# A change to a kernel

A Trainium2 kernel in raw Bass. Each change is traced through the code before it is run; then its result is given, and at the end why.

## The inputs

From the reference program:

~~~python
D_MODEL = 1024
BATCH = 1
SEQ = 1024
DEPTH = 1
HEAD_DIM = 64
N_SWA_HEADS = 8
N_SWA_KV = 2
WINDOW = 128
BLOCK = 128
N_DSA_HEADS = 4
N_IDX_HEADS = 4
IDX_DIM = 64
TOPK_MAX = 256
N_MEM_HEADS = 4
MEM_LEN = 256
N_BRANCH = 3
D_FF = 4 * D_MODEL
ROPE_THETA = 10000.0
EPS = 1e-6
SWA_WIDTH = N_SWA_HEADS * HEAD_DIM
SWA_KV_WIDTH = N_SWA_KV * HEAD_DIM
DSA_WIDTH = N_DSA_HEADS * HEAD_DIM
MEM_WIDTH = N_MEM_HEADS * HEAD_DIM
IN_SPLITS = (SWA_WIDTH, SWA_KV_WIDTH, SWA_KV_WIDTH,
             DSA_WIDTH, HEAD_DIM, HEAD_DIM,
             N_IDX_HEADS * IDX_DIM, IDX_DIM, N_IDX_HEADS,
             MEM_WIDTH, N_BRANCH * D_MODEL)
D_IN = sum(IN_SPLITS)
D_MIX = D_MODEL
D_MLSTM = D_MIX // 2
D_POOL = D_MIX - D_MLSTM
N_MLSTM_HEADS = 4
HEAD_DIM_2 = D_MLSTM // N_MLSTM_HEADS
POOL_WINDOWS = (2, 4, 8, 16)
N_POOL_GROUPS = len(POOL_WINDOWS)
POOL_GROUP_DIM = D_POOL // N_POOL_GROUPS
N_DIRS = 2
N_GATE_COLS = N_DIRS * 2 * N_MLSTM_HEADS
D_FF_2 = 4 * D_MODEL
CHUNK = 128
def setup_inputs(seed=0):
    out = dict(first_inputs(seed))
    for name, value in second_inputs(seed + 1).items():
        if name != "x":
            out[name + "_2"] = value
    return out
def setup_inputs(seed=0):
    import zlib
    import numpy as np
    out = dict(_drawn_inputs(seed))
    spreads = {}
    factors = {'g_mix': 5.251,
     'b_gate': 8.0,
     'sinks': 33.816,
     'g_mem': 8.0,
     'g_mlp': 2.777,
     'b_igate_2': 41.58,
     'g_head_2': 5.01}
    for name, (base, spread) in spreads.items():
        noise = np.random.default_rng([zlib.crc32(name.encode()), seed]).standard_normal(out[name].shape)
        drawn = base * np.exp(spread * noise) if base else spread * noise
        out[name] = __import__('jax').numpy.asarray(drawn.astype(out[name].dtype))
    for name, factor in factors.items():
        out[name] = (out[name] * factor).astype(out[name].dtype)
    return out
~~~

## The kernel

This version passes the check below. Parts that the changes do not touch are left out, as marked.

~~~python
import numpy as np
import concourse.bass as bass
from concourse import mybir
from collections import namedtuple
from contextlib import ExitStack
def build(nc, a, out):
    f32, f32r, i32 = mybir.dt.float32, mybir.dt.float32r, mybir.dt.int32
    ALU = mybir.AluOpType
    ACT = mybir.ActivationFunctionType
    AX = mybir.AxisListType
    ds = bass.ds
    P = 128
    S, D = 1024, 1024
# ... lines 14 to 27 left out
    gates_d = nc.dram_tensor("gates_scratch", (3 * D, S), f32).ap()
# ... lines 29 to 36 left out
    yh_d = nc.dram_tensor("yb_hi_scratch", (512, S), f32).ap()
    yl_d = nc.dram_tensor("yb_lo_scratch", (512, S), f32).ap()
    ctx = ExitStack()
    with ctx:
        BASE = (nc.sbuf_base + 31) // 32 * 32
        def at(name, shape, dt, offset):
            return nc.alloc_sbuf_tensor_at(name, shape, dt, offset=BASE + offset)
        CH = 8 * 512 * 4
        W = [(at(f"w{i}_hi", [P, 8, 512], f32r, 2 * i * CH),
              at(f"w{i}_lo", [P, 8, 512], f32r, (2 * i + 1) * CH)) for i in range(2)]
        NRAW = 4
        RAW0 = 4 * CH
        raw = at("w_raw", [P, NRAW, 512], f32, RAW0)
        SLOT0 = RAW0 + NRAW * 2048
        SLOT = 32768
        s0, s1, s2, s3 = [SLOT0 + i * SLOT for i in range(4)]
        MISC = SLOT0 + 4 * SLOT
        nc.alloc_sbuf_tensor("arena", [P, MISC + 8000 + BASE - nc.sbuf_base], mybir.dt.uint8)
        def act_pair(name, o):
            return (at(name + "_hi", [P, 8, HALF], f32r, o), at(name + "_lo", [P, 8, HALF], f32r, o + SLOT // 2))
        mcur = [MISC]
        def misc(name, shape, dt=f32):
            n = 4
            for v in shape[1:]:
                n *= v
            t = at(name, shape, dt, mcur[0])
            mcur[0] += (n + 31) // 32 * 32
            assert mcur[0] <= MISC + 8000, name
            return t
        ident = misc("ident", [P, P])
        cols = misc("cols", [P, P])
        ss = misc("ss", [P, 10])
        rst = misc("rst", [P, 3, 10])
        posT = misc("posT", [P, NT])
        sink_in = misc("sink_in", [P, 8])
        sink = misc("sink", [P, 8])
        mx = misc("mx", [P, 2, 4])
        nm = misc("nm", [P, 2, 4])
# ... lines 75 to 80 stand in the diff
        cand = misc("cand", [P, 6], i32)
        cnt = misc("cnt", [P, 6])
        tie = misc("tie", [P, 6])
        drop = misc("drop", [P, 6], i32)
        izero = misc("izero", [P, 1], i32)
        zero = misc("zero", [P, 1])
        one = misc("one", [P, 1])
        amod = misc("amod", [P, 16])
        gbias = misc("gbias", [8, 2])
        mpc = misc("mpc", [8, 17])
        hss = misc("hss", [P, 3, 32])
        nd = misc("nd", [P, 2, 4])
        smask = misc("smask", [P, 256])
        rowv = misc("rowv", [P, D])
        c_gmix, c_gmem, c_bgate, c_gmlp, c_gmix2, c_gffn2, c_ghead, c_pool, c_c = \
            0, 8, 16, 40, 48, 56, 64, 68, 72
        c_ada = 80
        NV = 128
        hT = [act_pair("hT0", s0), act_pair("hT1", s1)]
        xin = at("xin", [P, NT, D], f32, s2)
        q_sT = at("q_sT", [P, 4, S], f32, s2)
        k_sT = at("k_sT", [P, 2, S], f32, s2 + 16384)
        q_mT = at("q_mT", [P, 2, 4, 512], f32, 2 * CH)[:, :, :, 256:512].rearrange("p c k q -> p (c k) q")
        q_iT = [at(f"q_iT{h}", [P, S], f32r, s2 + 4096 * h if h < 3 else s3 + 10240) for h in range(4)]
        k_iT = [at("k_iT_hi", [P, S], f32r, mcur[0] - 4096), at("k_iT_lo", [P, S], f32r, s3)]
        q_dT = at("q_dT", [P, 2, S], f32, s2 + 24576)
        v_s = at("v_s", [P, NT, P], f32, s3)
        k_dT = at("k_dT", [P, S], f32, s3 + 4096)
        v_d = at("v_d", [P, NT, HD], f32, s3 + 8192)
        k_mT = at("k_mT", [P, 2, MEM], f32, s3 + 10240)
        v_m = at("v_m", [P, 2, MEM], f32, s3 + 12288)
        cosT = at("cosT", [P, NT, HD], f32, s3 + 14336)
        sinT = at("sinT", [P, NT, HD], f32, s3 + 16384)
        t3 = s3 + 18432
        ra, rb, qr = [[at(f"rope_{n}{i}", [P, 512], f32, t3 + 7168 * i + 2048 * j) for i in range(2)]
                      for j, n in enumerate("abq")]
        kd = [at(f"rope_k{i}", [P, 256], f32, t3 + 7168 * i + 6144) for i in range(2)]
        pr = at("probs", [P, 3, 4, 256], f32, t3)
# ... lines 119 to 135 left out
        gearly = [at(f"gstage_early{i}", [P, 512], f32, t3 + 6144 + 2048 * i) for i in range(2)]
# ... lines 137 to 193 left out
        Nx = at("Nx", [P, 2, 4, P + 1], f32, s1 + 24864)
        kn = [at(f"kn{c}", [P, 512], f32, (s2 if c < 4 else s3 + 16384) + 2048 * (c % 4)) for c in range(8)]
        Ew = at("Ew", [P, 2, 512], f32, s3 + 24576)
        ROWV = mcur[0] - 4096
        anti = at("anti", [P, P], f32, ROWV)
        dmask = at("dmask", [P, 2, P], f32, s3 + 4608)
        qc = at("qcols", [P, 3, 8, 8], f32, ROWV + 512)
        bc = at("bcast", [P, 8, 17], f32, ROWV + 1280)
        ec = at("ecols", [P, 4, 8, 8], f32, ROWV + 1824)
        sg = at("sg", [P, 2, 512], f32, s1 + 16544)
        yv = at("yv", [P, 2, 512], f32, s1 + 20640)
        yT = [act_pair("yT0", s2), act_pair("yT1", s3)]
        bank = [ctx.enter_context(nc.psum_tensor(f"bank{i}", [P, 512], f32)) for i in range(8)]
        XB = bank[4:]
        bit_f = XB[3][:, 0:32]
        bit_i, keep = [XB[3][:, o:o + n].bitcast(i32) for o, n in ((32, 32), (64, 6))]
        def sem(name):
            return ctx.enter_context(nc.semaphore(name))
        w_in = [sem(f"w_in{i}") for i in range(NRAW)]
        w_hi, w_lo = sem("w_hi"), sem("w_lo")
        group_done, group_free = sem("group_done"), sem("group_free")
        vec_in, mem_in, mask_made, ident_made, ifr_made = [sem(n) for n in
            ("vec_in", "mem_in", "mask_made", "ident_made", "ifr_made")]
        x_in = [sem(f"x_in{i}") for i in range(4)]
        n_ss, n_v, n_sq, n_xn, n_tr, n_hi, n_lo = [sem("norm_" + n) for n in
            ("sums", "inv", "sqrt", "xn", "tr", "hi", "lo")]
        pos_f, cols_tr, cols_ok = sem("pos_f"), sem("cols_tr"), sem("cols_ok")
        tab_r, tab_s = sem("tab_r"), sem("tab_s")
        r_ab, r_q, r_tr, r_ev, qm_mm, qm_ev = [sem(n) for n in ("rope_ab", "rope_q", "rope_tr", "rope_ev", "qm_mm", "qm_ev")]
        at_sc, at_s, at_mx, at_ex, at_p, at_tr, at_pt, at_pv, at_oh, at_ol = [sem("at_" + n) for n in
            ("sc", "s", "mx", "ex", "p", "tr", "pt", "pv", "oh", "ol")]
        at_od = [sem("at_od0"), sem("at_od1")]
        tk_cand, tk_sign = sem("topk_candidate"), sem("topk_signs")
        chain = sem("chain")
        r_lo = sem("rope_lo")
        is_sc, is_r, is_s = sem("isc_scores"), sem("isc_relu"), sem("isc_sum")
        g_out = [sem("gate_out0"), sem("gate_out1")]
# ... lines 231 to 236 stand in the diff
        n_mod, n_mod2 = sem("norm_mod"), sem("norm_mod_odd")
        so_out = [sem("so_out0"), sem("so_out1")]
        wp_in, p_in, p_mix, p_mm, p_hi, p_lo, p_out = [sem("pool_" + n) for n in
            ("w", "in", "mix", "mm", "hi", "lo", "out")]
        gb_in, c_made, vx_one, l_g2, l_rev, l_tr, l_rows, l_e, l_l, l_mp, l_colt, l_colj, l_col, l_ec, l_ce = [
            sem("lstm_" + n) for n in ("gb", "const", "one", "g2", "rev", "tr", "rows", "e", "l", "mp", "colt", "colj",
                                       "col", "ec", "ce")]
        m_s, m_e, m_x, m_vw, m_sw, m_p1, m_p2, m_nf, m_h, m_p3, m_c = [sem("rec_" + n) for n in
            ("s", "e", "x", "vw", "sw", "p1", "p2", "nf", "h", "p3", "c")]
        m_nx, m_nd = sem("rec_nx"), sem("rec_nd")
        rows_out, eb_in = sem("rows_out"), [sem(f"eb_in{i}") for i in range(4)]
        k_tr, k_n = sem("keys_tr"), sem("keys_n")
        y_sq, y_v, y_rt, y_n, y_tr, y_v2, y_hi, y_lo = [sem("y_" + n) for n in
            ("sq", "v", "rt", "n", "tr", "v2", "hi", "lo")]
        yb_in, x2_in = [[sem(f"{n}{i}") for i in range(2)] for n in ("yb_in", "x2_in")]
        y_sg = [sem("y_sg0"), sem("y_sg1")]
        gt_x, mod_out = sem("gt_x"), sem("mod_out")
        out_done = sem("out_done")
        st_in, st_m, st_s, st_hi, st_lo = [sem("st_in0"), sem("st_in1")], sem("st_m"), sem("st_s"), sem("st_hi"), sem("st_lo")
        X_LOADS = 16
        lo_in, la_in, l_part = x_in, [sem(f"late_rest{i}") for i in range(3)], sem("local_part")
        xs_in, x_add = [sem("xs_in0"), sem("xs_in1")], sem("x_add")
        Late = namedtuple("Late", "sem base")
        u_in, ho_c, ho_s = [Late(xs_in[0], 80), Late(xs_in[1], 48)], [Late(s, 384) for s in g_out], [Late(s, 64) for s in st_in]
        a_in = [Late(la_in[0], 48), Late(la_in[1], 48), Late(la_in[2], 32), Late(o_in, 128)]
        b_in = [Late(s, 48) for s in x_in]
        xr_out, xr_in = Late(vec_in, 192), Late(mem_in, 16)
        w_s, wq_hi, wq_lo, made, c_add, c_rl, c_sq = [Late(s, 24) for s in (at_sc, at_s, at_mx, at_ex, at_pv, at_oh, at_ol)]
        sn = [Late(s, 24) for s in (at_p, at_tr, at_pt)]
        h_s, f_tr, h_f, h_hi, h_lo, ht_d, ht_p = [Late(s, 24) for s in (r_ab, r_q, r_tr, r_ev, is_sc, is_r, is_s)]
        a_hi, a_lo, b_hi, b_lo, b_s = [Late(s, 32) for s in (tk_cand, tk_sign, d_s, d_ex, d_p)]
        st_done, bk_done = Late(d_tr, 48), Late(d_pt, 48)
        ev, f_r, f_gt = Late(d_sc, 16), Late(d_pv, 16), Late(gt_x, 16)
        w1 = a["w_in"][0]
        def kpieces(w, col, width):
            return [w[k * P:(k + 1) * P, col:col + width] for k in range(8)]
        def wide(w, row, tiles=4):
# ... lines 274 to 277 left out
        GG, GP, GO = 28, 76, 124
        HELD = 40
        def gate_tile(n):
            return (n // 2, n % 2) if n < 40 else (20 + n % 4, (n - 40) // 4)
        def gate_bank(n):
            return 3 if n >= HELD else n % 4
        SLICES = [(n, k) for n in range(HELD, 48) for k in (0, 2, 4, 6)]
        AHEAD = (4, 8, 12, 16, 20, 22, 24, 28, 32)
        BEHIND = (6, 10, 14, 17, 20, 23, 26, 29, 32)
        GATE_AT = {0: 40, 1: 41, 2: 42, 3: 43, 4: 44, 6: 45, 7: 46, 8: 47}
# ... lines 288 to 296 left out
        gstage = [at(f"gstage{i}", [P, 512], f32, mcur[0] - 4096 + 2048 * i) for i in range(2)]
# ... lines 298 to 355 left out
        def sum_bank(p, j):
            return bank[(0 if p in CHAIN_X else 4) + j]
# ... lines 358 to 366 left out
        def _(sp):
# ... lines 368 to 374 left out
            for j in range(4):
# ... lines 376 to 378 left out
                for name, row, n in (("g_mix", c_gmix, 8), ("g_mem", c_gmem, 8), ("b_gate", c_bgate, 24),
# ... lines 380 to 404 left out
            sp.wait_ge(group_done, GG + 44)
# ... lines 406 to 411 left out
            for b in range(2):
                sp.wait_ge(g_out[b], 16 * 24)
            for n in range(8):
# ... lines 415 to 420 left out
                sp.dma_start(stage[n % 2][:, :, :], gates_d[:, 0:HALF]
                             .rearrange("(b k p) q -> p b k q", b=3, p=P)[:, :, n, :]).then_inc(st_in[n % 2], 16)
            sp.wait_ge(group_done, GP + 24)
            def local_gate(j):
                if j >= 4:
                    sp.wait_ge(l_part, j - 3)
                sp.dma_start(late[:, 2 + j % 4, :], gates_d[j * P:(j + 1) * P, HALF:S]).then_inc(lo_in[j % 4], 16)
            def other_gates(j):
# ... lines 429 to 432 left out
                sp.dma_start(late[:, 2 * (j % 3):2 * (j % 3) + 2, :], gates_d[:, HALF:S]
# ... lines 434 to 797 left out
        def _(act):
# ... lines 799 to 814 left out
            def norm_hi(n0, groups):
                for n, (dst, gain, w) in enumerate(groups):
                    act.wait_ge(n_tr, n0 + n + 1)
                    A_(dst, XB[(n0 + n) % 4][:, 0:w], ACT.Copy, scale=cols[:, gain:gain + 1]).then_inc(n_hi, 1)
# ... lines 819 to 829 left out
            for g in range(4):
                act.wait_ge(group_done, g + 1)
                A_(k_mT[:, g, :] if g < 2 else v_m[:, g - 2, :], bank[g % 4][:, 0:256], ACT.Copy).then_inc(group_free, 1)
            act.wait_ge(tab_r, 1)
            A_(sinT[:, :, 0:32], red[:, :, :], ACT.Sin).then_inc(tab_s, 1)
            A_(ang[:, :, :], red[:, :, :], ACT.Sin, scale=0.5).then_inc(tab_s, 1)
            def rope_evac(r, kind, t):
# ... lines 837 to 839 left out
                if kind == 0:
                    A_(q_sT[:, :, ts], x, ACT.Copy, scale=0.125).then_inc(r_ev, 1)
                elif kind == 1:
                    A_(k_sT[:, :, ts], x[:, 0:2, :], ACT.Copy)
                    A_(q_dT[:, :, ts], x[:, 2:4, :], ACT.Copy, scale=0.125).then_inc(r_ev, 1)
# ... lines 845 to 850 left out
            def att_exp(u):
# ... lines 852 to 854 left out
                for i in range(4):
                    A_(pr[:, u % 3, i, 0:nk], pr[:, u % 3, i, 0:nk], ACT.Exp, bias=nm[:, u % 2, i:i + 1],
                       accum_out=rs[:, u % 2, i:i + 1])
                if kind == "swa":
                    l = A_(es[:, u % 2, :], es[:, u % 2, :], ACT.Exp)
                else:
                    l = A_(es[:, u % 2, :], nm[:, u % 2, :], ACT.Copy, scale=0.0)
# ... lines 862 to 867 left out
                nkc = 1 if kind == "swa" and b == 0 else 2
                for kc in range(nkc):
                    l = A_(pt[u % 2][:, kc, :], XB[2 + kc][:, :], ACT.Copy)
                l.then_inc(at_pt, 1)
            def att_oh(u):
                act.wait_ge(at_pv, u + 1)
                if u >= 2:
                    act.wait_ge(at_od[u % 2], 32 * (u // 2))
                A_(oh[u % 2][:, :], bank[2 + u % 2][:, 0:256], ACT.Copy).then_inc(at_oh, 1)
            def attend(u0, u1):
                for u in range(u0, u1 + 2):
                    if u < u1:
                        att_exp(u)
                    if u0 <= u - 1 < u1:
                        att_pt(u - 1)
                    if u0 <= u - 2:
                        att_oh(u - 2)
                    if u1 == NSWA and u % 4 == 1 and u > 1:
                        n = u // 4 - 1
                        act.wait_ge(qm_mm, n + 1)
                        A_(q_mT[:, 4 * (n // 2) + 2 * (n % 2):4 * (n // 2) + 2 * (n % 2) + 2, :],
                           XB[n % 2][:, :].rearrange("p (k q) -> p k q", q=256), ACT.Copy, scale=0.125).then_inc(qm_ev, 1)
            for r in range(16):
                if r == 0:
                    split_hi(C_KVQ, 0, 4)
                if r == 8:
                    split_hi(C_QM, 1, 12)
                rope_evac(r, r // 8, r % 8)
            attend(0, NSWA)
            split_hi(C_IDX, 0, 20)
            attend(NSWA, NSWA + 8)
            for r in range(16, 24):
                rope_evac(r, 3, r % 8)
                split_hi(C_GATE, 1, None, [r - 16])
            A_(cact[:, :], cols[:, c_c:c_c + 8], ACT.Exp, scale=-1.0).then_inc(ada_e, 1)
            def gate_out(n):
                q, r, (f, h) = n // 8, n % 2, gate_tile(n)
                o = (gstage if 16 <= n < HELD else gearly)[r]
# ... lines 906 to 919 stand in the diff
                act.wait_ge(is_sc, u + 1)
                for j in range((n + 511) // 512):
                    x = XB[2 * (u % 2) + j][:, 0:min(512, n - 512 * j)]
                    l = A_(x, x, ACT.Relu)
                l.then_inc(is_r, 1)
                if u % 4 == 0 and u:
                    gate_out(u // 4 - 1)
            gate_out(5)
            def sign_counts(k):
                act.wait_ge(tk_cand, k + 1)
                for b in SHARED:
                    l = A_(signs[b % 2][:, :], isc[b][:, :], ACT.Sign, bias=cand[:, b - 2:b - 1].bitcast(f32), scale=-1.0,
                           accum_out=cnt[:, b - 2:b - 1])
                l.then_inc(tk_sign, 1)
            def negated(b):
                act.wait_ge(sel_done, b - 1)
                n = (b + 1) * P
                A_(isc[b][:, 0:n], isc[b][:, 0:n], ACT.Copy, scale=-BIG).then_inc(sel_neg, 1)
            def dsa_exp(u):
                b, h = DSA[u]
                n, c = (b + 1) * P, slice(u % 4, u % 4 + 1)
                act.wait_ge(d_mx, u // 2 + 1)
                A_(pd[u % 4][:, 0:n], pd[u % 4][:, 0:n], ACT.Exp, bias=nm[:, 0, c], accum_out=rs[:, 0, c]).then_inc(d_ex, 1)
            def dsa_pt(u):
                b, h = DSA[u]
                for j in range(b // 4 + 1):
                    i = SLOT_OF[u, j]
                    m = min(4, b + 1 - 4 * j)
                    act.wait_ge(d_tr, i + 1)
                    if i >= 6:
                        act.wait_ge(d_pv, SLOTS[i - 6][0] // 2 + 1)
                    A_(ptd[i % 6][:, 0:m * P], bank[turn_bank(i)][:, 0:m * P], ACT.Copy).then_inc(d_pt, 1)
            for k in range(32):
                sign_counts(k)
                for n in range(6 + 3 * k // 4, 6 + 3 * (k + 1) // 4):
                    gate_out(n)
            for n in range(30, HELD):
                gate_out(n)
                if n >= 34:
                    negated(n - 32)
            act.wait_ge(g_out[0], 16 * 20)
            act.wait_ge(g_out[1], 16 * 20)
            for v in range(18):
                if v < 16:
                    dsa_exp(2 * v)
                    dsa_exp(2 * v + 1)
                if 1 <= v < 17:
                    dsa_pt(2 * v - 2)
# ... lines 968 to 973 stand in the diff
                    b = (v - 3) // 2
                    if b % 4 == 0:
                        act.wait_ge(group_done, GP if b else GG + 44)
                    act.wait_ge(d_pv, 2 * b + 2)
                    A_(oT[b // 4][0][:, 4:6, (b % 4) * P:(b % 4 + 1) * P],
                       bank[2][:, 0:256].rearrange("p (c q) -> p c q", q=P), ACT.Copy).then_inc(d_oh, 1)
            for n in range(16):
                h, j = n // 8, n % 8
                if n == 8:
                    act.wait_ge(group_done, GP + 28)
                    split_hi(C_OUT, 1, None, range(4))
                    act.wait_ge(group_done, GP + 32)
                    split_hi(C_OUT, 1, None, range(4, 8))
                act.wait_ge(st_s, 2 * n + 2)
                A_(mT[h][0][:, j, :], late[:, 2 * (j % 3), :] if h else stage[n % 2][:, 0, :], ACT.Copy).then_inc(st_hi, 1)
            split_hi(C_OUT + 1, 0, GO)
            def unit_hi(k, p, u):
                if p in (1, 2, 4):
                    act.wait_ge(u_in[u % 2].sem, u_in[u % 2].base + 16 * (8 * k + u // 2 + 1))
                else:
                    act.wait_ge(w_s.sem, w_s.base + 64 * k + 4 * u + SUM_AT[p])
                if u:
                    act.wait_ge(made.sem, made.base + NP * k + AT[p, u - 1])
                A_(wq[p][0][:, :, :], unit_operand(p, u), ACT.Copy).then_inc(wq_hi.sem, 1)
            def first_unit_hi(k, used):
                act.wait_ge(group_done, used)
                for p, u in SEQ:
                    if u == 0:
                        unit_hi(k, p, 0)
            first_unit_hi(0, GO + 8)
            def row_sum(j, t, junk):
                act.wait_ge(n_ss, 10 + 4 * j + t % 4)
                A_(junk[:, :], xs[:, t, :], ACT.Square, accum_out=ss[:, t:t + 1]).then_inc(n_ss, 1)
            def roots(j, h):
                act.wait_ge(n_v, 3 + j)
                A_(rst[:, 0, 4 * h:4 * h + 4], rst[:, 1, 4 * h:4 * h + 4], ACT.Sqrt).then_inc(n_sq, 1)
            def stats(j, h, junk, ready):
# ... lines 1011 to 1014 left out
            def ff_setup(k):
                def full(n):
# ... lines 1017 to 1019 left out
                    if k:
                        l = A_(o, x, ACT.Identity, scale=amod[:, 8 + i:9 + i], bias=modc[:, 24 + i:25 + i])
                    else:
                        l = A_(o, x, ACT.Copy, scale=cols[:, c_gmlp + i:c_gmlp + i + 1])
# ... lines 1024 to 1041 left out
            def part_kept(k, u, i):
# ... lines 1043 to 1048 left out
                A_(snap_of(u, i), bank[u % 2][:, :], ACT.Copy).then_inc(sn[i].sem, 1)
            def squared(k, u, i):
                x = stage_of(u)[:, i, :]
                if i == T_A12:
# ... lines 1053 to 1056 left out
                    A_(x, bank[u % 2][:, :], ACT.Relu).then_inc(c_rl.sem, 1)
# ... lines 1058 to 1119 left out
            def norm_mod_hi(n0, m0, a0, b0, tiles):
                for n in tiles:
# ... lines 1122 to 1125 left out
                    else:
                        act.wait_ge(n_tr, n0 + n + 1)
                        A_(x, x, ACT.Identity, scale=amod[:, a0 + k:a0 + k + 1], bias=modc[:, b0 + k:b0 + k + 1])\
# ... lines 1129 to 1140 left out
            def value_out(t):
                g = V_AT[t]
                act.wait_ge(group_done, g + 1)
                A_(vx[:, t, :, 0:P], bank[g % 4][:, :].rearrange("p (h e) -> p h e", e=P), ACT.Copy).then_inc(group_free, 1)
            def gates_out(n):
                g = G_AT[n]
                act.wait_ge(group_done, g + 1)
                A_(grow[:, 256 * n:256 * n + 256], bank[g % 4][0:16, 0:256], ACT.Copy).then_inc(group_free, 1)
# ... lines 1149 to 1160 left out
            for n in range(8):
# ... lines 1162 to 1165 left out
                A_(ogst[n % 2][:, :], bank[n % 4][:, :], ACT.Sigmoid).then_inc(group_free, 1)
                act.wait_ge(group_free, g + 1)
                act.dma_start(so_d[(n // 2) * P:(n // 2 + 1) * P, (n % 2) * 512:(n % 2 + 1) * 512], ogst[n % 2][:, :])\
                    .then_inc(so_out[n % 2], 16)
                if n == 3:
                    act.wait_ge(l_rows, 1)
                    A_(rtmp0[:, :], rtmp0[:, :], ACT.Exp).then_inc(l_e, 1)
                    act.wait_ge(l_e, 1)
                    A_(rtmp0[:, :], rtmp0[:, :], ACT.Ln, bias=1.0).then_inc(l_l, 1)
            split_hi(C_K, 1, GU)
            def query_out(n):
                act.wait_ge(group_done, GQ + n + 1)
                A_(qhT[:, n // 2, (n % 2) * 512:(n % 2 + 1) * 512], bank[n % 4][:, :], ACT.Copy, scale=qscale)\
                    .then_inc(group_free, 1)
            act.wait_ge(vx_one, 1)
            for g in range(4):
                for h in range(2):
# ... lines 1183 to 1185 left out
                    A_(up[:, 8 + 512 * h:520 + 512 * h], bank[h][:, :], ACT.Copy).then_inc(group_free, 1)
                act.wait_ge(group_free, GU + 4 * g + 2)
# ... lines 1188 to 1194 left out
                for h in range(2):
                    act.wait_ge(group_done, GU + 4 * g + 2 + h + 1)
                    A_(khT[:, g, h * 512:(h + 1) * 512], bank[2 + h][:, :], ACT.Copy).then_inc(group_free, 1)
                if g == 0:
                    act.wait_ge(l_ce, 1)
                    A_(ec[:, :, :, :], ec[:, :, :, :], ACT.Exp).then_inc(l_ec, 1)
                for h in range(2):
# ... lines 1202 to 1209 left out
                    A_(x, x, ACT.Copy, scale=cols[:, c_pool + g:c_pool + g + 1]).then_inc(p_hi, 1)
# ... lines 1211 to 1219 left out
            def weights(m):
                s_, d = MU[m]
                act.wait_ge(m_e, m + 1)
                for h in range(4):
                    x = Ew[:, d, h * P:(h + 1) * P]
                    l = A_(x, x, ACT.Exp, bias=qc[:, 0, s_, 4 * d + h:4 * d + h + 1])
# ... lines 1226 to 1236 left out
            def first_sum(m):
# ... lines 1238 to 1240 left out
                for h in range(4):
                    l = A_(hsum[c // 4][:, c % 4, h * P:(h + 1) * P], Nx[:, d, h, 0:P], ACT.Copy, scale=nd[:, d, h:h + 1])
                l.then_inc(m_h, 1)
            weights(0)
            for m, (s_, d) in enumerate(MU):
# ... lines 1246 to 1250 left out
                for j in range(2):
                    l = A_(Nx[:, d, 2 * j:2 * j + 2, :], bank[2 + j][:, 0:258].rearrange("p (h e) -> p h e", h=2), ACT.Copy)
# ... lines 1253 to 1270 left out
            for t in range(4, 8):
                A_(xs[:, t, :], xs[:, t, :], ACT.Copy, scale=rst[:, 0, t:t + 1]).then_inc(n_mod, 1)
        @block.vector
        def _(dve):
            tt, tsc, stt = nc.vector.tensor_tensor, nc.vector.tensor_scalar, nc.vector.scalar_tensor_tensor
            count = [0]
            def link(ins):
                count[0] += 1
                ins.then_inc(chain, 1)
                dve.wait_ge(chain, count[0])
# ... lines 1281 to 1287 left out
            def norm_rstd(lo, hi, k):
                v, r, s = rst[:, 2, lo:hi], rst[:, 1, lo:hi], rst[:, 0, lo:hi]
                link(tsc(v, ss[:, lo:hi], 1.0 / D, EPS, ALU.mult, ALU.add))
                nc.vector.reciprocal(r, v).then_inc(n_v, 1)
# ... lines 1292 to 1296 left out
            def norm_lo(n0, groups):
                for n, (hi, lo, gain, w) in enumerate(groups):
                    dve.wait_ge(n_hi, n0 + n + 1)
                    stt(lo, XB[(n0 + n) % 4][:, 0:w], cols[:, gain:gain + 1], hi.bitcast(f32), ALU.mult,
# ... lines 1301 to 1307 left out
            nc.vector.tensor_copy(cols[:, 0:NV], XB[0][:, 0:NV])
# ... lines 1309 to 1335 left out
            def rope_products(r, g, kind, t):
# ... lines 1337 to 1340 left out
                ps = bank[g % 4]
# ... lines 1342 to 1352 left out
                dve.sem_inc(group_free, 1)
            ttr = nc.vector.tensor_tensor_reduce
            def att_scores(u):
# ... lines 1356 to 1360 left out
                for i in range(4):
                    x = (bank if kind == "swa" or u % 2 else XB)[i // 2][:, (i % 2) * nk:(i % 2 + 1) * nk]
# ... lines 1363 to 1372 left out
            def att_norm(u):
# ... lines 1374 to 1377 left out
                link(nc.vector.reciprocal(rs[:, u % 2, :], rs[:, u % 2, :]))
# ... lines 1379 to 1381 left out
            def att_lo(u):
                dve.wait_ge(at_oh, u + 1)
                tt(ol[u % 2][:, :], bank[2 + u % 2][:, 0:256], oh[u % 2][:, :].bitcast(f32), ALU.subtract).then_inc(at_ol, 1)
# ... lines 1385 to 1410 left out
                    q = q_iT[h][64:128, ts]
                    l = tt(q, XB[2 + t % 2][64:128, h * P:(h + 1) * P], q.bitcast(f32), ALU.subtract)
                l.then_inc(r_lo, 1)
            for r in range(16, 24):
                rope_products(r, 4 + r, 3, r % 8)
                if r > 17:
                    index_lo(r - 18)
                    split_lo(C_GATE, 1, [r - 18])
            for t in (6, 7):
                index_lo(t)
                split_lo(C_GATE, 1, [t])
            dve.wait_ge(r_tr, 24)
            nc.vector.memset(isc[6][:, 7 * P:8 * P], -3.0e38)
            for u, (b, h) in enumerate(ISC):
                n = (b + 1) * P
                dve.wait_ge(is_r, u + 1)
                for j in range((n + 511) // 512):
                    w = min(512, n - 512 * j)
                    x, o = XB[2 * (u % 2) + j][:, 0:w], isc[b][:, 512 * j:512 * j + w]
                    if h == 0:
                        l = tsc(o, x, wi[:, b, 0:1], None, ALU.mult)
                    else:
                        l = stt(o, x, wi[:, b, h:h + 1], o, ALU.mult, ALU.add)
                l.then_inc(is_s, 1)
                dve.wait_ge(is_s, u + 1)
                if h == 3:
                    link(tt(isc[b][:, n - P:n], isc[b][:, n - P:n], smask[:, P:2 * P], ALU.add))
            def count_from(bits, op, blocks):
                for b in blocks:
                    n = (b + 1) * P
                    count[0] += 1
                    tsc(cmpj[:, 0:n], isc[b][:, 0:n], bits[:, b - 2:b - 1].bitcast(f32), None, op, ALU.add,
                        accum_out=cnt[:, b - 2:b - 1]).then_inc(chain, 1)
                    dve.wait_ge(chain, count[0])
            dve.wait_ge(ada_e, 1)
            link(tsc(cact[:, :], cact[:, :], 1.0, None, ALU.add))
            link(nc.vector.reciprocal(cact[:, :], cact[:, :]))
            link(tt(cact[:, :], cact[:, :], cols[:, c_c:c_c + 8], ALU.mult))
# ... lines 1449 to 1454 stand in the diff
            dve.wait_ge(tk_sign, 1)
            link(tsc(thr[:, 0:4], cnt[:, 0:4], TOPK - 0.5, -1.0, ALU.is_lt, ALU.mult))
            link(tsc(thr[:, 4:6], cnt[:, 4:6], SIGNS, -1.0, ALU.is_gt, ALU.mult))
            for j in range(31):
                l = nc.vector.memset(bit_f[:, j:j + 1], float(2 ** (30 - j)))
            link(l)
            link(nc.vector.tensor_copy(bit_i[:, 0:31], bit_f[:, 0:31]))
            link(tt(cand[:, :], thr[:, :], bit_i[:, 0:1].broadcast_to([P, 6]), ALU.bitwise_xor))
            dve.sem_inc(tk_cand, 1)
            for j in range(31):
                for b in range(2, 6):
                    count[0] += 1
                    tsc(cmpj[:, 0:(b + 1) * P], isc[b][:, :], cand[:, b - 2:b - 1].bitcast(f32), None, ALU.is_ge,
                        ALU.add, accum_out=cnt[:, b - 2:b - 1]).then_inc(chain, 1)
                    dve.wait_ge(chain, count[0])
                    if b == 2:
                        nxt = bit_i[:, j + 1:j + 2] if j < 30 else izero[:, 0:1]
                        count[0] += 1
                        tt(keep[:, :], cand[:, :], nxt.broadcast_to([P, 6]), ALU.bitwise_xor).then_inc(chain, 1)
                link(stt(drop[:, 0:4], cnt[:, 0:4], TOPK - 0.5, bit_f[:, j:j + 1].broadcast_to([P, 4]), ALU.is_lt, ALU.mult))
                dve.wait_ge(tk_sign, j + 2)
                link(stt(drop[:, 4:6], cnt[:, 4:6], SIGNS, bit_f[:, j:j + 1].broadcast_to([P, 2]), ALU.is_gt, ALU.mult))
                last = thr if j == 30 else cand
                link(tt(last[:, :], keep[:, :], drop[:, :], ALU.bitwise_xor))
                if j < 30:
                    dve.sem_inc(tk_cand, 1)
            count_from(thr, ALU.is_gt, range(2, NT))
            for i in range(2):
                dve.wait_ge(g_out[i], 16 * 8)
            above, more, less = tie[:, 0:2], tie[:, 2:4], tie[:, 4:6]
            for i, b in enumerate(SHARED):
                n, t_ = (b + 1) * P, thr[:, 4 + i:5 + i].bitcast(f32)
                link(tsc(rel[:, 0:n], isc[b][:, 0:n], t_, 3.0e38, ALU.is_le, ALU.mult))
                link(ttr(rel[:, 0:n], isc[b][:, 0:n], rel[:, 0:n], 1.0, 3.0e38, ALU.add, ALU.min, above[:, i:i + 1]))
            link(tsc(more, cnt[:, 4:6], TOPK - 0.5, None, ALU.is_ge))
            link(tsc(less, cnt[:, 4:6], TOPK - 0.5, None, ALU.is_lt))
            t_ = thr[:, 4:6].bitcast(f32)
            link(tt(above, above, more, ALU.mult))
# ... lines 1493 to 1511 left out
                pieces = [slice(j, min(j + 512, n)) for j in range(0, n, 512)]
                for j, w in enumerate(pieces):
                    for e in range(2):
                        u = 2 * v + e
                        if e == 1 and j == 0 and v >= 2:
                            dve.wait_ge(d_tr, SLOT_OF[u - 4, DSA[u - 4][0] // 4] + 1)
                        X, x = score_bank(v, e, j)[:, 0:w.stop - w.start], pd[u % 4]
                        c = slice(u % 4, u % 4 + 1)
                        last = j == len(pieces) - 1
                        if b < 2:
                            if b == 1:
                                nc.vector.tensor_copy(x[:, 0:P], X[:, 0:P])
                            tt(x[:, n - P:n], X[:, n - P:n], smask[:, P:2 * P], ALU.add).then_inc(d_s, 1)
                        else:
                            l = ttr(x[:, w], X, isc[b][:, w], 1.0, -3.0e38 if j == 0 else mx[:, 1, c], ALU.add, ALU.max,
                                    mx[:, 0 if last else 1, c])
                            if last:
                                l.then_inc(d_s, 1)
                            else:
                                count[0] += 1
                                l.then_inc(chain, 1)
                    if not last:
                        dve.wait_ge(chain, count[0])
                dve.wait_ge(d_s, 2 * v + 2)
                if b < 2:
                    for e in range(2):
                        u = 2 * v + e
                        l = nc.vector.tensor_reduce(out=mx[:, 0, u % 4:u % 4 + 1], in_=pd[u % 4][:, 0:n], axis=AX.X, op=ALU.max)
                    link(l)
                c = slice(2 * v % 4, 2 * v % 4 + 2)
                tsc(nm[:, 0, c], mx[:, 0, c], -1.0, None, ALU.mult).then_inc(d_mx, 1)
            def dsa_normalized(v):
                n = (v // 2 + 1) * P
                c = slice(2 * v % 4, 2 * v % 4 + 2)
                dve.wait_ge(d_ex, 2 * v + 2)
                link(nc.vector.reciprocal(rs[:, 0, c], rs[:, 0, c]))
                for u in (2 * v, 2 * v + 1):
# ... lines 1549 to 1559 stand in the diff
                    q = slice((b % 4) * P, (b % 4 + 1) * P)
                    tt(oT[b // 4][1][:, 4:6, q], bank[2][:, 0:256].rearrange("p (c q) -> p c q", q=P),
                       oT[b // 4][0][:, 4:6, q].bitcast(f32), ALU.subtract).then_inc(d_ol, 1)
            def merged_lo(n):
                h, j = n // 8, n % 8
                G = late[:, 2 * (j % 3), :] if h else stage[n % 2][:, 0, :]
                dve.wait_ge(st_hi, n + 1)
                tt(mT[h][1][:, j, :], G, mT[h][0][:, j, :].bitcast(f32), ALU.subtract).then_inc(st_lo, 1)
            def gated(o, gate, g):
                dve.wait_ge(group_done, g + 1)
                tt(o, gate, XB[g % 4][:, :], ALU.mult).then_inc(group_free, 1)
            for n in range(8):
                G = stage[n % 2]
                dve.wait_ge(st_in[n % 2], 16 * (n // 2 + 1))
                for i in range(3):
                    gated(G[:, i, :], G[:, i, :], GP + 3 * n + i)
                dve.wait_ge(group_free, GP + 3 * n + 3)
                dve.sem_inc(st_m, 1)
                merged_lo(n)
            for j in range(8):
                dve.wait_ge(lo_in[j % 4], X_LOADS + 16 * (j // 4 + 1))
                gated(lpart[:, j, :], late[:, 2 + j % 4, :], GP + 24 + j)
                dve.wait_ge(group_free, GP + 25 + j)
                dve.sem_inc(l_part, 1)
                if j == 4:
                    dve.wait_ge(w_lo, 8 * (C_PD + 1))
                if j >= 4:
                    split_lo(C_OUT, 1, (j - 4,))
            for j in range(8):
                dve.wait_ge(la_in[j % 3], 16 * (j // 3 + 1))
                i, n = 2 * (j % 3), 8 + j
                for e in range(2):
                    G = late[:, i + e, :]
                    gated(G, G, GP + 32 + 2 * j + e)
                dve.wait_ge(group_free, GP + 33 + 2 * j)
                tt(late[:, i, :], lpart[:, j, :], late[:, i, :], ALU.add).then_inc(st_s, 1)
                dve.wait_ge(group_free, GP + 34 + 2 * j)
                dve.wait_ge(st_s, 2 * n + 1)
# ... lines 1598 to 1616 left out
            for c in range(2):
# ... lines 1618 to 1621 left out
                for t in range(NT):
# ... lines 1623 to 1629 left out
                    tt(x, x, bank[g % 4][:, :], ALU.add).then_inc(group_free, 1)
                    if c == 1:
                        dve.wait_ge(group_free, g + 1)
# ... lines 1633 to 1638 left out
            def hidden_added(k, u, i):
# ... lines 1640 to 1647 left out
                tt(x, bank[b][:, :], snap_of(u, j), ALU.add).then_inc(c_add.sem, 1)
# ... lines 1649 to 1710 left out
            def ff(k, beside):
# ... lines 1712 to 1727 left out
                if k == 0:
                    dve.wait_ge(ada_mm, 12)
                    tt(modc[:, :], bank[4][:, 0:48], cols[:, c_ada:c_ada + 48], ALU.add).then_inc(ada_ok, 1)
                    dve.wait_ge(ada_ok, 1)
                    for i, (g, sc) in enumerate(((c_gmix2, 8), (c_gffn2, 32))):
                        link(tsc(amod[:, 8 * i:8 * i + 8], modc[:, sc:sc + 8], 1.0, None, ALU.add))
                        link(tt(amod[:, 8 * i:8 * i + 8], amod[:, 8 * i:8 * i + 8], cols[:, g:g + 8], ALU.mult))
# ... lines 1735 to 1873 left out
            def weighted(m):
# ... lines 1875 to 1877 left out
                tt(Ew[:, d, :], Ew[:, d, :], bank[m % 2][:, :], ALU.mult).then_inc(m_sw, 1)
            masked(0)
            weighted(0)
            for m, (s_, d) in enumerate(MU):
# ... lines 1882 to 1884 left out
                if m < 14:
# ... lines 1886 to 1889 left out
                    for h in range(4):
                        l = stt(Cx[:, d, h, :], Cx[:, d, h, :], ec[:, 3, s_, 4 * d + h:4 * d + h + 1],
                                bank[6 + h // 2][:, (h % 2) * 129:(h % 2 + 1) * 129], ALU.mult, ALU.add)
# ... lines 1893 to 1901 left out
                for h in range(4):
                    l = stt(Nx[:, d, h, :], bank[4 + h // 2][:, (h % 2) * 129:(h % 2 + 1) * 129],
# ... lines 1904 to 1908 left out
                if s_ < 4:
                    nc.vector.reciprocal(nd[:, d, :], nd[:, d, :]).then_inc(m_nd, 1)
                    continue
                link(nc.vector.reciprocal(nd[:, d, :], nd[:, d, :]))
# ... lines 1913 to 1919 left out
            nc.vector.reciprocal(r_, v_).then_inc(y_v, 1)
# ... lines 1921 to 1928 left out
            for n in range(8):
# ... lines 1930 to 1933 left out
                stt(yv[:, n % 2, :], XB[n % 4][:, :], cols[:, c_ghead + n % 4:c_ghead + n % 4 + 1], sg[:, n % 2, :],
# ... lines 1935 to 1939 left out
            for c in range(2):
                if c == 1:
                    first_unit_lo(1)
                for t in range(NT):
# ... lines 1944 to 1947 left out
                    x, b = xs[:, t, 512 * c:512 * c + 512], bank[g % 4][:, :]
# ... lines 1949 to 1952 left out
                    dve.sem_inc(group_free, 1)
# ... lines 1954 to 1968 left out
        def _(pe):
# ... lines 1970 to 1977 left out
            def group(g, b, width, pairs, rows=P):
                if not (isinstance(g, int) and g < 4):
                    pe.wait_ge(group_free, g - 3)
                product(bank[b][0:rows, 0:width], pairs).then_inc(group_done, 1)
# ... lines 1982 to 2034 left out
            def att_scores(u):
# ... lines 2036 to 2041 left out
                for i in range(4):
# ... lines 2043 to 2048 left out
                    l = mm((bank if kind == "swa" or u % 2 else XB)[par][:, (i // 2) * nk:(i // 2 + 1) * nk], l_, r_, start=True, stop=True)
# ... lines 2050 to 2061 left out
            def att_out(u):
# ... lines 2063 to 2067 left out
                for par in range(2):
                    o = bank[2 + u % 2][64 * par:64 * par + 64, :]
# ... lines 2070 to 2115 left out
            pe.wait_ge(group_free, 20)
# ... lines 2117 to 2121 left out
            def gate_steps(n, k0, k1):
                par, (f, h), o = (C_GATE + n // 8) % 2, gate_tile(n), bank[gate_bank(n)]
                fs = slice(f % 4 * P, (f % 4 + 1) * P)
                if k0 == 0:
                    pe.wait_ge(group_free, GG + (n if n >= HELD else n - 3))
# ... lines 2127 to 2159 left out
            for n in range(6, HELD):
# ... lines 2161 to 2176 left out
            def dsa_transposes(u):
                b, h = DSA[u]
                pe.wait_ge(d_p, u + 1)
                for j in range(b + 1):
                    i = SLOT_OF[u, j // 4]
                    if j % 4 == 0 and i == RING3 + 2:
                        pe.wait_ge(group_free, GP)
                    elif j % 4 == 0 and i >= 2:
                        pe.wait_ge(d_pt, i - (1 if i < RING3 + 2 else 2))
                    l = nc.tensor.transpose(bank[turn_bank(i)][:, (j % 4) * P:(j % 4 + 1) * P],
# ... lines 2187 to 2189 left out
            def dsa_out(v):
# ... lines 2191 to 2194 left out
                for j in range(b + 1):
                    for e in range(2):
                        i = SLOT_OF[2 * v + e, j // 4]
                        l = mm(bank[2][64 * e:64 * e + 64, p * P:(p + 1) * P], v_d[:, j, :],
# ... lines 2199 to 2212 left out
            for v in range(18):
# ... lines 2214 to 2218 left out
                if v == 1:
                    pe.wait_ge(group_free, GG + HELD)
# ... lines 2221 to 2257 left out
            def modulation(n):
                pe.wait_ge(ada_s, 8 * n + 8)
                for e in range(4):
                    l = mm(bank[4][:, 4 * n + e:4 * n + e + 1], adac[:, e * P:(e + 1) * P], one[:, :], start=True, stop=True)
                l.then_inc(ada_mm, 1)
            def ff(k, x0, g1):
# ... lines 2264 to 2272 left out
                pe.wait_ge(group_free, g1)
                if k == 0:
                    pe.wait_ge(h_f.sem, h_f.base + 16)
                for m, (p, u) in enumerate(SEQ):
# ... lines 2277 to 2287 left out
                    o = bank[{2: 2, 5: 3, 3: 3}.get(p, u % 2)][:, :]
# ... lines 2289 to 2362 left out
            def behind_o(n):
                if n == 0:
                    pe.wait_ge(group_free, GOO)
# ... lines 2366 to 2419 left out
            pe.wait_ge(group_free, GO2)
            pe.wait_ge(l_ec, 1)
            def scores(m):
# ... lines 2423 to 2426 left out
                for h in range(4):
                    l = mm(bank[m % 2][:, h * P:(h + 1) * P], khT[:, h, c * P:(c + 1) * P], qhT[:, h, c * P:(c + 1) * P],
# ... lines 2429 to 2433 left out
            for m, (s_, d) in enumerate(MU):
                c = 7 * d + s_ * (1 - 2 * d)
                if m < 14:
# ... lines 2437 to 2439 left out
                    for h in range(4):
                        l = mm(bank[6 + h // 2][:, (h % 2) * 129:(h % 2 + 1) * 129], kn[c][:, h * P:(h + 1) * P],
# ... lines 2442 to 2448 left out
                for h in range(4):
                    l = mm(bank[4 + h // 2][:, (h % 2) * 129:(h % 2 + 1) * 129], qhT[:, h, c * P:(c + 1) * P],
# ... lines 2451 to 2455 left out
                for h in range(4):
                    l = mm(bank[2 + h // 2][:, (h % 2) * 129:(h % 2 + 1) * 129], Ew[:, d, h * P:(h + 1) * P],
# ... lines 2458 to 2491 left out
~~~

## The check

Each version is built for the chip and then run in the instruction-level simulator with its race detector on. The run must end, and the outputs must be finite and agree with the reference within bounds. A version can fail by a data race, a semaphore race, a deadlock, NaN or inf, wrong values, a read of memory that it has not written, or a refusal by the build. The simulator fills memory that was never written with NaN and refuses most reads of bytes that still belong to an earlier tile. The race detector takes semaphore waits and drains, with what follows from them, as order. Queue order serves between TensorE's matmuls and transposes, except in the row-tile case below; on another engine it does not order a compute instruction's write after an earlier compute instruction's read, whatever the distance. It also counts as data races, when nothing orders them, two engines on one PSUM bank and 32-partition quadrant, reads included; two matmuls from different row tiles of one tiling mode into one bank and quadrant; and two Pool instructions in which different Q7 cores both read or both write the same 16 partitions, the cores being counted from each operand's start partition. A wait on an engine's compute instruction covers its earlier compute instructions. Most reads of SBUF or PSUM bytes last written under another tensor's name are refused, padding included.

## Change 1, to the kernel above

~~~diff
--- before.py
+++ after.py
@@ -75,6 +75,7 @@
         rs = misc("rs", [P, 2, 4])
         es = misc("es", [P, 2, 4])
         wi = misc("wi", [P, NT, 4])
+        nbg = misc("neg_gate_bias", [P, 4])
         modc = misc("modc", [P, 48])
         cact = misc("cact", [P, 8])
         thr = misc("thr", [P, 6], i32)
@@ -231,6 +232,7 @@
         d_sc, d_s, d_mx, d_ex, d_p, d_tr, d_pt, d_pv, d_oh, d_ol = [sem("dsa_" + n) for n in
             ("sc", "s", "mx", "ex", "p", "tr", "pt", "pv", "oh", "ol")]
         sel_done, sel_neg = sem("sel_done"), sem("sel_neg")
+        g_one = sem("held_gate")
         ada_in, ada_s, ada_mm, ada_e, ada_ok = [sem("ada_in0"), sem("ada_in1")], sem("ada_sum"), sem("ada_mm"), sem("ada_e"), sem("ada_ok")
         o_in = sem("o_in")
         row_in, x_gain, x_kept = sem("row_in"), sem("x_gain"), sem("x_kept")
@@ -906,14 +908,24 @@
                 act.wait_ge(group_done, GG + n + 1)
                 if n >= 2:
                     act.wait_ge(g_out[r], 16 * (n // 2))
-                A_(o[:, :], bank[gate_bank(n)][:, :], ACT.Sigmoid, bias=cols[:, c_bgate + f:c_bgate + f + 1])\
-                    .then_inc(group_free, 1)
-                act.wait_ge(group_free, GG + n + 1)
-                act.dma_start(gates_d[f * P:(f + 1) * P, h * 512:(h + 1) * 512], o[:, :]).then_inc(g_out[r], 16)
+                if n >= HELD:
+                    A_(o[:, :], bank[gate_bank(n)][:, :], ACT.Exp, scale=-1.0, bias=nbg[:, f - 20:f - 19])\
+                        .then_inc(group_free, 1)
+                else:
+                    A_(o[:, :], bank[n % 4][:, :], ACT.Sigmoid, bias=cols[:, c_bgate + f:c_bgate + f + 1])\
+                        .then_inc(group_free, 1)
+                    gate_store(n)
                 if n % 8 < 6:
                     split_hi(C_GATE + 1 + q, (C_GATE + 1 + q) % 2, None, [n % 8 + 2])
                 elif n % 8 == 7 and q < 5:
                     split_hi(C_GATE + 2 + q, (C_GATE + 2 + q) % 2, None, range(2))
+            def gate_store(n):
+                r, (f, h) = n % 2, gate_tile(n)
+                o = (gstage if 16 <= n < HELD else gearly)[r]
+                act.wait_ge(group_free, GG + n + 1)
+                if n >= HELD:
+                    act.wait_ge(g_one, n - HELD + 1)
+                act.dma_start(gates_d[f * P:(f + 1) * P, h * 512:(h + 1) * 512], o[:, :]).then_inc(g_out[r], 16)
             split_hi(C_GATE + 1, 0, None, range(2))
             for u, (b, h) in enumerate(ISC):
                 n = (b + 1) * P
@@ -968,6 +980,8 @@
                     dsa_pt(2 * v - 1)
                 if v in GATE_AT:
                     gate_out(GATE_AT[v])
+                if v - 3 in GATE_AT:
+                    gate_store(GATE_AT[v - 3])
                 if v in (10, 12):
                     split_hi(C_PD, 0, GP, range(0, 4) if v == 10 else range(4, 8))
                 if v >= 3 and v % 2 == 1:
@@ -1449,6 +1463,7 @@
             link(nc.vector.memset(one[:, :], 1.0))
             link(nc.vector.memset(izero[:, :], 0))
             link(nc.vector.memset(cand[:, :], 0))
+            link(tsc(nbg[:, :], cols[:, c_bgate + 20:c_bgate + 24], -1.0, None, ALU.mult))
             dve.sem_inc(tk_cand, 1)
             SIGNS = D - 2 * TOPK + 1.5
             count_from(cand, ALU.is_ge, range(2, 6))
@@ -1549,11 +1564,18 @@
                     tsc(pd[u % 4][:, 0:n], pd[u % 4][:, 0:n], rs[:, 0, u % 4:u % 4 + 1], None, ALU.mult).then_inc(d_p, 1)
             for b in range(2, NT):
                 select(b)
+            def held_gate(n):
+                o = gearly[n % 2][:, :]
+                dve.wait_ge(group_free, GG + n + 1)
+                link(tsc(o, o, 1.0, None, ALU.add))
+                nc.vector.reciprocal(o, o).then_inc(g_one, 1)
             for v in range(19):
                 if v < 16:
                     dsa_masked(v)
                 if 1 <= v < 17:
                     dsa_normalized(v - 1)
+                if v - 2 in GATE_AT:
+                    held_gate(GATE_AT[v - 2])
                 if v >= 4 and v % 2 == 0:
                     b = (v - 4) // 2
                     dve.wait_ge(d_oh, b + 1)
~~~

### Trace

1. Hunks in order.
 - The `misc` hunk adds `nbg`, [P, 4] f32, between `wi` and `modc`; every later misc tile moves up.
 - The semaphore hunk adds `g_one`.
 - The ScalarE `gate_out` hunk gives n >= HELD (40..47) an Exp with `scale=-1.0` and bias `nbg[:, f - 20:f - 19]` into `gearly[r]`. Its store moves to the new `gate_store(n)`, which waits on `g_one` and increments `g_out[r]`.
 - The ScalarE DSA loop hunk calls `gate_store(GATE_AT[v - 3])` after `gate_out(GATE_AT[v])`.
 - The first VectorE hunk writes `nbg` from `cols[:, c_bgate + 20:c_bgate + 24]`.
 - The last VectorE hunk adds `held_gate(n)`: add 1, reciprocal in place in `gearly[n % 2]`, run at `v - 2 in GATE_AT`.

2. Space, in bytes from MISC. Running sums:
 - ident 512, cols 1024, ss 1088, rst 1216, posT 1248, sink_in 1280, sink 1312, mx 1344, nm 1376, rs 1408, es 1440, wi 1568.
 - nbg adds 32 (16 rounded up): 1600.
 - modc 1792, cact 1824, thr 1856, cand 1888, cnt 1920, tie 1952, drop 1984, izero 2016, zero 2048, one 2080, amod 2144, gbias 2176, mpc 2272, hss 2656, nd 2688, smask 3712, rowv 7808.
 - The assert is `mcur[0] <= MISC + 8000`, so 192 bytes remain. The views at `mcur[0] - 4096` (`k_iT_hi`, `gstage`, the ROWV tiles) move with rowv and still fit it.

3. Are the `nbg` values right and written in time? `gate_tile(n)` for n >= 40 gives `(20 + n % 4, (n - 40) // 4)`, so `f - 20` is 0..3 and the slices 0:1..3:4 are in bounds. The columns are 16 + 20..23 = 36..39, inside b_gate's 24 columns at 16. The write is a `link`, and `dve.sem_inc(tk_cand, 1)` follows it. ScalarE passes `act.wait_ge(tk_cand, k + 1)` in `sign_counts(0)` long before gate 40. The read is ordered after the write.

4. Is the arithmetic a sigmoid? Exp gives exp(-x - b); VectorE adds 1 and takes the reciprocal, which is 1/(1 + exp(-(x + b))). The operands are legal: ScalarE reads a PSUM bank with a [P, 1] pointer bias, and VectorE works in SBUF with an immediate. Overflow would need x + b near -88. The scale of the drawn weights is not printed, so nothing is concluded from that.

5. Is VectorE's read of `gearly` ordered? `held_gate(40)` waits `group_free` >= GG + 41. The Exp of gate 40 makes the 41st gate increment, gates 0..39 making the first 40. The `link` orders the add before the reciprocal, and `g_one` 1 follows the reciprocal. The store of gate 40 waits `g_one` >= 1. That edge is sound.

6. Schedule on ScalarE. GATE_AT is `{0: 40, 1: 41, 2: 42, 3: 43, 4: 44, 6: 45, 7: 46, 8: 47}`. By iteration:
 - v = 0: gate_out(40).
 - v = 1: gate_out(41).
 - v = 2: gate_out(42); v - 3 = -1, so no store.
 - v = 3: gate_out(43), then gate_store(40).
 - v = 4: gate_out(44), then gate_store(41).
 - v = 11: gate_store(47).
 Two staging slots therefore serve gates whose stores lag by three iterations.

7. Does the slot's reuse wait agree with that order? The unchanged lines in `gate_out` are `if n >= 2:` and `act.wait_ge(g_out[r], 16 * (n // 2))`, before the new branch, so they apply to held gates too. `g_out[0]` rises by 16 per even store.
 - After gates 0, 2, .., 38 it is 16 * 20 = 320, which `act.wait_ge(g_out[0], 16 * 20)` before the loop confirms.
 - gate_out(40): needs 16 * 20 = 320, met.
 - gate_out(41): needs 320 on `g_out[1]`, met by the stores of 1..39.
 - gate_out(42): needs 16 * 21 = 336 on `g_out[0]`. The missing 16 is the store of gate 40.

8. Who issues that store? Only `gate_store(40)`, by `act.dma_start`, on ScalarE's own queue at v = 3, after gate_out(42) at v = 2. The Trainium skill's architecture page states that each engine has its own instruction stream and its own program counter, so ScalarE cannot pass the wait to reach a later DMA trigger in that stream.

9. Could another increment lift `g_out[0]` to 336? SP waits `16 * 24` on both before loading gates: 24 stores per parity, exactly 48 gates. The later use, `ho_c = Late(s, 384)`, starts at 384, after all of those. No printed line adds to it between 320 and 336, and an extra 16 there would break those bases. The wait cannot be met.

10. Do the others unblock it? VectorE reaches `held_gate(40)` at v = 2 and can raise `g_one` to 1, but nobody on another queue performs the store. TensorE can supply gate 42's product: its wait `group_free` >= GG + 42 is met by the Exp of gate 41. ScalarE's `group_done` wait is then passed and it stops at `g_out[0]`. With ScalarE stuck before `dsa_exp(6)`, `d_ex` cannot reach the 8 that VectorE's `dsa_normalized(3)` needs, and the rest follow.

11. Remaining places, briefly. `gate_store` is defined before the first call of `gate_out`, so the name resolves. For n < HELD it repeats the old wait and store, with `bank[n % 4]` equal to `gate_bank(n)`. The `g_one` counts run 1..8 in gate order on both sides, in agreement. No earlier fault appears.

12. Weighing: the cycle of step 7 depends on program order of one queue and on exact counts, so it holds on every schedule. ScalarE waits at gate 42 for a store that it would issue only one iteration later. The forecast is a deadlock.

Verdict before the run: it deadlocks (chance of passing: 3 in 100).

### Result

The version deadlocked.

~~~text
DeadlockException: Deadlock detected!
simulate(): machine quiescent with 49 timeline(s) still parked — deadlock:
  core 0 I-16232: parked on SemWait { wait: SyncWait { sync_type: semaphore, id: 107, ant_name: Some("group_free"), wait_mode: sem_ge_imm, wait_value: Some(71), wait_reg: None }, receive_overhead_ns: 29 }
  core 0 I-2608: parked on SemWait { wait: SyncWait { sync_type: semaphore, id: 104, ant_name: Some("w_hi"), wait_mode: sem_ge_reg, wait_value: None, wait_reg: Some("Poo
~~~

## Trying a fix

Steps 7 and 8 found it: `group_free` 71 is GG + 43, gate 43's wait for gate 42's Exp, withheld at `g_out[0]` 336. The `w_hi` line is cut. A repair must issue each store before its slot's next `gate_out`, and after `held_gate`.

~~~diff
--- before.py
+++ after.py
@@ -979,8 +979,8 @@
                     dsa_pt(2 * v - 2)
                     dsa_pt(2 * v - 1)
+                if v - 2 in GATE_AT:
+                    gate_store(GATE_AT[v - 2])
                 if v in GATE_AT:
                     gate_out(GATE_AT[v])
-                if v - 3 in GATE_AT:
-                    gate_store(GATE_AT[v - 3])
                 if v in (10, 12):
                     split_hi(C_PD, 0, GP, range(0, 4) if v == 10 else range(4, 8))
~~~

Stores 40 to 47 now fall at v = 2, 3, 4, 5, 6, 8, 9, 10, each before the `gate_out` that reuses its slot. VectorE runs the matching `held_gate` at the same v, right after `dsa_normalized(v - 1)`, which ScalarE's preceding `dsa_pt` calls already need, so no new cycle appears. Store counts still end at 24 per parity. The remaining risk is a hidden fault in left-out users of `gearly`'s bytes, or numerical error; neither is indicated. Chance of passing: 88 in 100.

The patched version passed the check.

The run confirms that storing gate n before gate n + 2 reuses its slot removes the deadlock; the patched version was not run on a chip. The patch cures the fault and keeps the deferred sigmoid, but gives up one iteration of slack between `held_gate` and its store. The forecast's "each before the `gate_out` that reuses its slot" holds for gates 40 to 45; 46 and 47 have no later held gate.

## Why change 1 failed

A wait must not stand ahead, in one engine's stream, of the instruction that meets it. This follows from the single instruction stream per engine and the code's store counts. Before the change each `gate_out` issued its own store at once, so the reuse wait counted only stores already issued. The Trainium skill's page on debugging hangs lists unsatisfiable waits as a cause, so a chip would hang too; not run.

The trace in hindsight. The forecast was right. Steps 7 and 8 decided it and hold. Step 5 holds: `held_gate` waits on `group_free` >= GG + n + 1, which covers ScalarE's Exp. The Exp is also ordered before VectorE's add by `dsa_normalized(v - 1)`, which runs just before `held_gate`: its wait for `d_ex` >= 2 * v counts the `dsa_exp` calls of iteration v - 1, and these follow `gate_out(GATE_AT[v - 2])` on ScalarE. Step 9's "No printed line adds to it" leaves the omitted lines open; the deadlock agrees with it. The overflow doubt in step 4 is not settled by the failing run; the patched version keeps the Exp and reciprocal and passed on the check's inputs.

To carry over. When a store is deferred on the same queue that later waits for its slot to be free, compare the deferral with the number of staging slots: the store must be issued before the wait that counts it.
